# A change to a kernel

A Trainium2 kernel in Tile for eight cores. Each change is traced through the code before it is run; then its result is given, and at the end why.

## The inputs

From the reference program:

~~~python
D_MODEL = 1024
BATCH = 1
SEQ = 512
DEPTH = 1
CHUNK = 64
N_HEADS = 8
HEAD_DIM = 64
D_ATTN = N_HEADS * HEAD_DIM
LEFT_CHUNKS = 8
BAND = (LEFT_CHUNKS + 1) * CHUNK
REL_CLIP = 128
N_REL = 2 * REL_CLIP + 1
D_CONV = D_MODEL // 2
CONV_W = 31
N_BRANCH = 2
D_IN = 2 * D_CONV + 3 * D_ATTN + N_BRANCH * D_MODEL
PEER_HEADS = 8
PEER_NKEYS = 128
PEER_N = PEER_NKEYS * PEER_NKEYS
PEER_DQ = 256
PEER_DH = PEER_DQ // 2
PEER_TOPK = 16
PEER_BLOCK = 128
EPS = 1e-6
NEG_INF = -1e30
kernel_name = 'hybrid_conv_chunkattn_peer_adaln'
_drawn_inputs = setup_float32
def setup_float32(seed: int = 0) -> dict:
    key = jax.random.key(0)
    ks = jax.random.split(key, 24)
    f32 = jnp.float32
    def nrm(k, shape, scale):
        return jax.random.normal(k, shape, f32) * scale
    L, D = DEPTH, D_MODEL
    return {
        'x': nrm(ks[0], (BATCH, SEQ, D), 1.0),
        'c': nrm(ks[1], (BATCH, D), 1.0),
        'w_ada': nrm(ks[2], (L, D, 6 * D), 0.5 * D ** -0.5),
        'b_ada': nrm(ks[3], (L, 6 * D), 0.02),
        'norm1_g': 1.0 + nrm(ks[4], (L, D), 0.1),
        'norm2_g': 1.0 + nrm(ks[5], (L, D), 0.1),
        'w_in': nrm(ks[6], (L, D, D_IN), D ** -0.5),
        'conv_dw': nrm(ks[7], (L, CONV_W, D_CONV), CONV_W ** -0.5),
        'conv_b': nrm(ks[8], (L, D_CONV), 0.02),
        'conv_ln_g': 1.0 + nrm(ks[9], (L, D_CONV), 0.1),
        'conv_ln_b': nrm(ks[10], (L, D_CONV), 0.02),
        'w_conv_out': nrm(ks[11], (L, D_CONV, D), D_CONV ** -0.5),
        'q_norm_g': 1.0 + nrm(ks[12], (L, HEAD_DIM), 0.1),
        'k_norm_g': 1.0 + nrm(ks[13], (L, HEAD_DIM), 0.1),
        'rel_bias': nrm(ks[14], (L, N_HEADS, N_REL), 0.5),
        'w_attn_out': nrm(ks[15], (L, D_ATTN, D), D_ATTN ** -0.5),
        'w_out': nrm(ks[16], (L, D, D), D ** -0.5),
        'peer_wq': nrm(ks[17], (L, D, PEER_HEADS * PEER_DQ), D ** -0.5),
        'peer_keys': nrm(ks[18], (L, PEER_HEADS, 2, PEER_NKEYS, PEER_DH), PEER_DH ** -0.5),
        'peer_u': nrm(ks[19], (L, PEER_N, D), D ** -0.5),
        'peer_v': nrm(ks[20], (L, PEER_N, D), PEER_HEADS ** -0.5),
    }
def setup_float32(seed=0):
    import zlib
    import numpy as np
    out = dict(_drawn_inputs(seed))
    spreads = {}
    factors = {'b_ada': 4.096,
     'norm1_g': 4.14,
     'norm2_g': 2.697,
     'conv_b': 8.0,
     'conv_ln_g': 4.216,
     'conv_ln_b': 23.077,
     'q_norm_g': 8.0,
     'k_norm_g': 8.0,
     'rel_bias': 4.995}
    for name, (base, spread) in spreads.items():
        noise = np.random.default_rng([zlib.crc32(name.encode()), seed]).standard_normal(out[name].shape)
        drawn = base * np.exp(spread * noise) if base else spread * noise
        out[name] = __import__('jax').numpy.asarray(drawn.astype(out[name].dtype))
    for name, factor in factors.items():
        out[name] = (out[name] * factor).astype(out[name].dtype)
    return out
def setup_inputs():
    return {k: jnp.asarray(v).astype(jnp.bfloat16) for k, v in setup_float32(0).items()}
~~~

## The kernel

This version passes the check below. Parts that the changes do not touch are left out, as marked.

~~~python
from concourse import mybir
import concourse.bass as bass
from concourse.masks import make_identity
BF = mybir.dt.bfloat16
F32 = mybir.dt.float32
U32 = mybir.dt.uint32
ALU = mybir.AluOpType
AF = mybir.ActivationFunctionType
AX = mybir.AxisListType
EN = mybir.EngineType
GROUPS = [list(range(8))]
EPS = 1e-6
NEG = -3.0e38
def input_shard_spec():
    eight = ("core_a", "core_b", "hbm")
    return {
        "peer_u": (None, eight, None),
        "peer_v": (None, eight, None),
    }
def kernel(tc, ins, outs):
    nc = tc.nc
    V, S, T, P, Q = nc.vector, nc.scalar, nc.tensor, nc.gpsimd, nc.sync
    def exchange(dst, src, **kw):
        red = "reduce" in kw
        with tc.collective(replica_groups=GROUPS, shared_outs=[dst], shared_ins=[src] if red else [], sems=1) as cc:
            (r,) = cc.sems
            inc = cc.remote_dma_broadcast_einops(dst, src, remote_sem=r, **kw)
            cc.wait_inc(r, inc, acquire=[dst], acquire_for_writing=[src] if red else [])
    def exchanges(*parts):
        with tc.collective(replica_groups=GROUPS, shared_outs=[p[0] for p in parts], sems=len(parts)) as cc:
            incs = []
            for (dst, src, kw), r in zip(parts, cc.sems):
                incs.append((r, cc.remote_dma_broadcast_einops(dst, src, remote_sem=r, **kw), dst))
            for r, inc, dst in incs:
                cc.wait_inc(r, inc, acquire=[dst])
    x, w_in = ins["x"], ins["w_in"]
    with tc.sbuf_pool(name="const", bufs=1) as cst, tc.sbuf_pool(name="big", bufs=1) as big, \
            tc.psum_pool(name="ps", bufs=8) as psp, tc.tile_pool(name="dr", bufs=1, space=bass.MemoryType.DRAM) as drp, \
            tc.manual_schedule(engines={EN.PE, EN.Activation, EN.DVE, EN.SP, EN.Pool}):
        def bank(dt=F32):
            return psp.tile([128, 512] if dt == F32 else [128, 1024], dt, tag="b", name="b")
        wa = big.tile([128, 16384], BF, tag="r1", name="xa")
        xt = wa[:, 6144:10240].rearrange("p (t n) -> p t n", t=4)
        wab = wa[:, 10240:12288].rearrange("p (b n) -> p b n", b=8)
        wqkv = wa[:, 12288:13824].rearrange("p (b n) -> p b n", b=8)
        wgt = wa[:, 13824:15872].rearrange("p (b n) -> p b n", b=8)
        wad = [wa[:, 0:2048].rearrange("p (b n) -> p b n", b=8), wa[:, 2048:6144].rearrange("p (b n) -> p b n", b=8)]
        ust = big.tile([128, 16, 1024], BF, tag="r2", name="ust")
        wy = big.tile([128, 16, 1024], BF, tag="wv", name="wy")
        wco, wao, wot = wy[:, 0:4, :], wy[:, 4:8, :], wy[:, 8:16, :]
        wqh = cst.tile([128, 8, 256], BF, name="wqh")
        keyT = cst.tile([128, 2, 128], BF, name="keyT")
        fr = tc.sbuf_pool(name="front", bufs=1)
        frp = fr.__enter__()
        ccol = frp.tile([128, 8], BF, name="ccol")
        S.dma_start(out=ccol[:], in_=ins["c"][0, :].rearrange("(p b) -> p b", b=8))
        epst = cst.tile([128, 1], F32, name="epst")
        V.memset(epst[:], EPS)
        dmy = cst.tile([128, 1], F32, name="dmy")
        S.activation(out=dmy[:], in_=epst[:], func=AF.Tanh)
        S.dma_start(out=xt[:, 2, :], in_=x[0, 256:384, :])
        brows = frp.tile([72, 128], BF, name="brows")
        rows_of = lambda n: ins[n][0, :].rearrange("(b p) -> b p", p=128)
        S.dma_start(out=brows[0:48, :], in_=rows_of("b_ada"))
        S.dma_start(out=brows[48:56, :], in_=rows_of("norm1_g"))
        ident = cst.tile([128, 128], BF, name="ident")
        make_identity(nc, ident[:])
        rb = frp.tile([1, 257], BF, name="rb")
        P.dma_start(out=rb[:], in_=ins["rel_bias"][0, bass.ds(nc.gpsimd.partition_id(), 1), :])
        flip = cst.tile([128, 128], BF, name="flip")
        P.memset(flip[:], 0.0)
        P.affine_select(out=flip[:], in_=flip[:], compare_op=ALU.not_equal, fill=1.0, base=-127,
                        pattern=[[1, 128]], channel_multiplier=1)
        cw = frp.tile([16, 2, 64], BF, name="cw")
        P.memset(cw[:], 0.0)
        def load_x(t):
            Q.dma_start(out=xt[:, t, :], in_=x[0, 128 * t:128 * t + 128, :])
        def load_ada(h):
            w = 256 + 256 * h
            Q.dma_start(out=wad[h], in_=ins["w_ada"][0, :, bass.ds(pid * w + 2048 * h, w)].rearrange("(p b) n -> p b n", b=8))
        load_x(0)
        load_x(1)
        pid = nc.sync.partition_id()
        load_ada(0)
        load_x(3)
        Q.dma_start(out=cw[0:15, :, :], in_=ins["conv_dw"][0, 0:30, bass.ds(pid * 64, 64)].rearrange("(a b) c -> a b c", b=2))
        Q.dma_start(out=cw[15:16, 0, :], in_=ins["conv_dw"][0, 30:31, bass.ds(pid * 64, 64)])
        def wcol(dst, base, n):
            Q.dma_start(out=dst, in_=w_in[0, :, bass.ds(pid * n + base, n)].rearrange("(b p) n -> p b n", p=128))
        for j in range(2):
            wcol(wqkv[:, :, 64 * j:64 * j + 64], 1024 + 512 * j, 64)
        qkg = frp.tile([128, 2, 64], BF, name="qkg")
        for j, n in enumerate(("q_norm_g", "k_norm_g")):
            P.dma_start(out=qkg[:, j, :], in_=ins[n][0:1, :].to_broadcast([128, 64]))
        P.dma_start(out=brows[56:64, :], in_=rows_of("norm2_g"))
        P.dma_start(out=brows[64:68, :], in_=rows_of("conv_ln_g"))
        P.dma_start(out=brows[68:72, :], in_=rows_of("conv_ln_b"))
        cbrow = frp.tile([1, 64], BF, name="cbrow")
        xo = frp.tile([64, 1024], BF, name="xo")
        kst = frp.tile([128, 2, 128], BF, name="kst")
        def loads_a():
            wcol(wqkv[:, :, 128:192], 2048, 64)
            for j in range(4):
                wcol(wab[:, :, 64 * j:64 * j + 64], 512 * (j // 2), 64)
            Q.dma_start(out=fdr[:], in_=frow[:])
            for j in range(2):
                wcol(wgt[:, :, 128 * j:128 * j + 128], 2560 + 1024 * j, 128)
            fap = fdr[:]
            Q.dma_start(out=mb[:], in_=bass.AP(fap.tensor, fap.offset, [[1, 128], [1, 512]]))
            load_ada(1)
            Q.dma_start(out=cbrow[:], in_=ins["conv_b"][0:1, bass.ds(pid * 64, 64)])
            load_u(0)
            Q.dma_start(out=wao, in_=ins["w_attn_out"][0].rearrange("(b p) n -> p b n", p=128))
            Q.dma_start(out=wco, in_=ins["w_conv_out"][0].rearrange("(b p) n -> p b n", p=128))
            for t in range(4):
                Q.dma_start(out=xo[16 * t:16 * t + 16, :], in_=x[0, bass.ds(pid * 16 + 128 * t, 16), :])
            half_wot(0)
        def half_wot(z):
            Q.dma_start(out=wot[:, 4 * z:4 * z + 4, :], in_=ins["w_out"][0, 512 * z:512 * z + 512, :].rearrange("(b p) n -> p b n", p=128))
        def load_u(g):
            Q.dma_start(out=ust[:, 4 * g:4 * g + 4, :],
                        in_=ins["peer_u"][0, 512 * g:512 * g + 512, :].rearrange("(i j) d -> j i d", j=128))
        def loads_b():
            load_u(1)
            load_u(2)
            Q.dma_start(out=wqh[:], in_=ins["peer_wq"][0, :, bass.ds(pid * 256, 256)].rearrange("(b p) n -> p b n", p=128))
            Q.dma_start(out=kst[:], in_=ins["peer_keys"][0, bass.ds(pid, 1)].rearrange("h z k d -> k (h z) d"))
            load_u(3)
        identf = cst.tile([128, 128], F32, name="identf")
        V.tensor_copy(out=identf[:], in_=ident[:])
        onesf = cst.tile([128, 128], F32, name="onesf")
        V.memset(onesf[:], 1.0)
        onesb = cst.tile([128, 128], BF, name="onesb")
        V.memset(onesb[:], 1.0)
        meanb = cst.tile([128, 128], BF, name="meanb")
        V.memset(meanb[:], 1.0 / 1024)
        mhalf = cst.tile([128, 1], F32, name="mhalf")
        V.memset(mhalf[:], -0.5)
        cf = frp.tile([128, 3, 8], F32, name="cf")
        chl = frp.tile([128, 8, 2], BF, name="chl")
        S.activation(out=cf[:, 0, :], in_=ccol[:], func=AF.Tanh, scale=0.5)
        S.activation(out=dmy[:], in_=epst[:], func=AF.Sqrt)
        V.scalar_tensor_tensor(out=cf[:, 1, :], in0=cf[:, 0, :], scalar=1.0, in1=ccol[:], op0=ALU.add, op1=ALU.mult)
        V.tensor_scalar(out=cf[:, 2, :], in0=cf[:, 1, :], scalar1=0.5, scalar2=None, op0=ALU.mult)
        V.tensor_copy(out=chl[:, :, 0], in_=cf[:, 2, :])
        V.tensor_tensor(out=chl[:, :, 1], in0=cf[:, 2, :], in1=chl[:, :, 0], op=ALU.subtract)
        fdr = drp.tile([1, 640], BF, name="fdr")
        mb = frp.tile([128, 512], BF, name="mb")
        frow = frp.tile([1, 640], BF, name="frow")
        def bias_row():
            V.tensor_copy(out=frow[:, 0:384], in_=rb[:, 256:257].to_broadcast([1, 384]))
            pc, pf = bank(BF), bank()
            rc = frp.tile([128, 2], BF, name="rc")
            for k in range(2):
                T.transpose(pc[:, 2 * k:2 * k + 1], rb[:, 128 - 128 * k:256 - 128 * k], ident[0:1, 0:1])
            V.tensor_copy(out=rc[:], in_=pc[:, 0:4].rearrange("p (a b) -> p a b", b=2)[:, :, 0])
            for k in range(2):
                T.matmul(pf[0:1, 128 * k:128 * k + 128], lhsT=rc[:, k:k + 1], rhs=flip[:], start=True, stop=True)
            V.tensor_copy(out=frow[:, 384:640], in_=pf[0:1, 0:256])
        f1 = tc.sbuf_pool(name="f1", bufs=1)
        f1p = f1.__enter__()
        ss = frp.tile([128, 4], F32, name="ss")
        rs = frp.tile([128, 2, 4], F32, name="rs")
        rh = frp.tile([128, 4], BF, name="rh")
        junk = f1p.tile([128, 1024], BF, tag="rsb", name="junk")
        dg = f1p.tile([128, 8, 128], BF, tag="dg", name="dg")
        xT = ust[:, 8:12, :].rearrange("p i d -> p (i d)").rearrange("p (b l) -> p b l", b=8)
        def turn_x(t, copy):
            pt = bank(BF)
            for b in range(8):
                T.transpose(pt[:, 128 * b:128 * b + 128], xt[:, t, 128 * b:128 * b + 128], ident[:])
            copy(out=xT[:, :, 128 * t:128 * t + 128], in_=pt[:].rearrange("p (b l) -> p b l", b=8))
        def square(t):
            S.activation(out=junk[:], in_=xt[:, t, :], func=AF.Square, accum_out=ss[:, t:t + 1])
        def modcols(h):
            n = 2 + 2 * h
            pm = bank()
            for k in range(n):
                for b in range(8):
                    T.matmul(pm[:, 2 * k:2 * k + 2], lhsT=wad[h][:, b, 128 * k:128 * k + 128], rhs=chl[:, b, :], start=b == 0, stop=b == 7)
            mc = frp.tile([128, n], F32, name="mc%d" % h)
            V.tensor_reduce(out=mc[:], in_=pm[:, 0:2 * n].rearrange("p (k z) -> p k z", z=2), axis=AX.X, op=ALU.add)
            return mc
        square(0)
        square(2)
        V.scalar_tensor_tensor(out=wa[:, 2048:3072], in0=xt[:, 1, :], scalar=1.0, in1=xt[:, 1, :], op0=ALU.mult, op1=ALU.mult, accum_out=ss[:, 1:2])
        turn_x(0, V.tensor_copy)
        turn_x(1, V.tensor_copy)
        mc = modcols(0)
        modx = cst.tile([128, 8, 2], F32, name="modx")
        exchange(modx[:], mc[:], repeat="R p f -> S p R f")
        V.tensor_copy(out=wqkv[0:1, 0, 128:129], in_=mc[0:1, 0:1])
        turn_x(2, V.tensor_copy)
        square(3)
        S.activation(out=rs[:, 0, :], in_=ss[:], func=AF.Sqrt, scale=1.0 / 1024, bias=epst[:])
        pt = bank(BF)
        T.transpose(pt[:, 0:72], brows[:], ident[0:72, 0:72])
        bc = cst.tile([128, 72], F32, name="bc")
        V.tensor_copy(out=bc[:], in_=pt[:, 0:72])
        bias_row()
        loads_a()
        turn_x(3, S.copy)
        id2 = frp.tile([128, 64], BF, name="id2")
        P.tensor_tensor(out=id2[:], in0=ident[:, 0:64], in1=ident[:, 64:128], op=ALU.add)
        dtap = frp.tile([128, 16, 64], BF, name="dtap")
        mod = cst.tile([128, 48], F32, name="mod")
        a1 = cst.tile([128, 8], F32, name="a1")
        V.reciprocal(out=rs[:, 0, :], in_=rs[:, 0, :])
        V.tensor_copy(out=rh[:], in_=rs[:, 0, :])
        V.tensor_tensor(out=rs[:, 1, :], in0=rs[:, 0, :], in1=rh[:], op=ALU.subtract)
        P.tensor_tensor(out=dg[:], in0=ident[:].unsqueeze(1).to_broadcast([128, 8, 128]),
                        in1=rs[:].rearrange("p z t -> p (z t)").unsqueeze(2).to_broadcast([128, 8, 128]), op=ALU.mult)
        V.tensor_tensor(out=mod[:, 0:16], in0=modx[:].rearrange("p r f -> p (r f)"), in1=bc[:, 0:16], op=ALU.add)
        V.scalar_tensor_tensor(out=a1[:], in0=mod[:, 8:16], scalar=1.0, in1=bc[:, 48:56], op0=ALU.add, op1=ALU.mult)
        qk = frp.tile([128, 4, 128], F32, name="qk")
        vv = frp.tile([128, 4, 64], BF, name="vv")
        hh = f1p.tile([128, 8, 512], BF, name="hh")
        with tc.sbuf_pool(name="hp", bufs=1) as hp:
            whi = hp.tile([128, 8, 192], BF, name="whi")
            wlo = hp.tile([128, 8, 128], BF, name="wlo")
            shl = hp.tile([128, 2, 8], BF, name="shl")
            rbs = hp.tile([128, 512], F32, name="rbs")
            prb, pbi = bank(), bank()
            pq = [bank() for _ in range(4)]
            def wide(b):
                xs = hp.tile([128, 512], F32, name="xs", bufs=3)
                if b in (5, 7):
                    P.tensor_tensor(out=xs[:], in0=xT[:, b, :], in1=rbs[:], op=ALU.mult)
                else:
                    V.tensor_tensor(out=xs[:], in0=xT[:, b, :], in1=prb[:], op=ALU.mult)
                S.activation(out=hh[:, b, :], in_=xs[:], func=AF.Identity, scale=a1[:, b:b + 1], bias=mod[:, b:b + 1])
            for b in range(8):
                S.activation(out=whi[:, b, :], in_=wqkv[:, b, :], func=AF.Copy, scale=a1[:, b:b + 1])
            for b in range(8):
                V.scalar_tensor_tensor(out=wlo[:, b, :], in0=wqkv[:, b, 0:128], scalar=a1[:, b:b + 1], in1=whi[:, b, 0:128], op0=ALU.mult, op1=ALU.subtract)
                if b == 1:
                    V.tensor_copy(out=shl[:, 0, :], in_=mod[:, 0:8])
                    V.tensor_tensor(out=shl[:, 1, :], in0=mod[:, 0:8], in1=shl[:, 0, :], op=ALU.subtract)
                for t in range(4):
                    T.matmul(pq[t][:, 0:192], lhsT=xT[:, b, 128 * t:128 * t + 128], rhs=whi[:, b, :], start=b == 0, stop=False)
                    T.matmul(pq[t][:, 0:128], lhsT=xT[:, b, 128 * t:128 * t + 128], rhs=wlo[:, b, :], start=False, stop=b == 7)
                if b == 3:
                    for t in range(4):
                        for z in range(2):
                            T.matmul(prb[:, 128 * t:128 * t + 128], lhsT=onesb[:], rhs=dg[:, 4 * z + t, :], start=z == 0, stop=z == 1)
                    S.copy(out=rbs[:], in_=prb[:])
                if b == 5:
                    for c in range(8):
                        for z in range(2):
                            T.matmul(pbi[:, 0:192], lhsT=shl[:, z, c:c + 1].to_broadcast([128, 128]), rhs=wqkv[:, c, :],
                                     start=c == 0 and z == 0, stop=c == 7 and z == 1)
            for b in range(8):
                wide(b)
            bis = hp.tile([128, 192], F32, name="bis")
            V.tensor_copy(out=bis[:], in_=pbi[:, 0:192])
            for t in range(4):
                V.scalar_tensor_tensor(out=qk[:, t, :], in0=pq[t][:, 0:128], scalar=rs[:, 0, t:t + 1], in1=bis[:, 0:128], op0=ALU.mult, op1=ALU.add)
            for t in range(4):
                V.scalar_tensor_tensor(out=vv[:, t, :], in0=pq[t][:, 128:192], scalar=rs[:, 0, t:t + 1], in1=bis[:, 128:192], op0=ALU.mult, op1=ALU.add)
            pt = bank(BF)
            T.transpose(pt[:, 0:16], cw[:].rearrange("a b c -> a (b c)"), ident[0:16, 0:16])
            wtap = frp.tile([128, 16], F32, name="wtap")
            S.mul(out=wtap[:], in_=pt[:, 0:16], mul=0.5)
        ssq = frp.tile([128, 8], F32, name="ssq")
        sq = f1p.tile([128, 8, 64], F32, tag="rsb", name="sq")
        for t in range(2):
            for a in range(2):
                S.activation(out=sq[:, 2 * t + a, :], in_=qk[:, t, 64 * a:64 * a + 64], func=AF.Square, accum_out=ssq[:, 2 * t + a:2 * t + a + 1])
        V.memset(mb[64:128, 448:512], -1.0e30)
        P.tensor_tensor(out=dtap[:], in0=id2[:].unsqueeze(1).to_broadcast([128, 16, 64]),
                        in1=wtap[:].unsqueeze(2).to_broadcast([128, 16, 64]), op=ALU.mult)
        iom = cst.tile([128, 128, 16], BF, name="iom")
        a2 = cst.tile([128, 8], F32, name="a2")
        ga1 = cst.tile([128, 8], F32, name="ga1")
# ... lines 275 to 281 left out
        V.tensor_tensor(out=sq[:, 4:8, :], in0=qk8[:, 4:8, :], in1=qk8[:, 4:8, :], op=ALU.mult)
        V.tensor_reduce(out=ssq[:, 4:8], in_=sq[:, 4:8, :], axis=AX.X, op=ALU.add)
        rq = f2p.tile([128, 4, 2], F32, name="rq")
        S.activation(out=rq[:].rearrange("p t a -> p (t a)"), in_=ssq[:], func=AF.Sqrt, scale=1.0 / 64, bias=epst[:])
        gq = f2p.tile([128, 64], F32, name="gq")
        V.scalar_tensor_tensor(out=gq[:], in0=qkg[:, 0, :], scalar=0.125, in1=qkg[:, 1, :], op0=ALU.mult, op1=ALU.mult)
        V.reciprocal(out=rq[:], in_=rq[:])
        u2 = frp.tile([128, 544], BF, name="u2")
        P.memset(u2[:], 0.0)
        tb = f1p.tile([128, 512], F32, tag="dg", name="tb")
        tb1 = f2p.tile([64, 512], F32, name="tb1")
        ta = f2p.tile([64, 512], F32, name="ta")
        S.activation(out=tb[:], in_=pab[1][:], func=AF.Tanh, scale=0.5)
        S.activation(out=tb1[:], in_=tb[0:64, :], func=AF.Identity, bias=onesf[0:64, 0:1])
        S.copy(out=ta[:], in_=pab[0][0:64, :])
        qn = f2p.tile([128, 2, 4, 64], F32, name="qn")
        hl5 = f2p.tile([128, 4, 5, 64], BF, name="hl5")
        qk4 = qk[:].rearrange("p t (a d) -> p t a d", a=2)
        P.tensor_tensor(out=qn[:, 0], in0=qk4[:, :, 0, :], in1=rq[:, :, 0:1].to_broadcast([128, 4, 64]), op=ALU.mult)
        P.tensor_copy(out=hl5[:, :, 0, :], in_=qn[:, 0])
        P.tensor_tensor(out=hl5[:, :, 1, :], in0=qn[:, 0], in1=hl5[:, :, 0, :], op=ALU.subtract)
        V.tensor_tensor(out=qn[:, 1], in0=qk4[:, :, 1, :], in1=gq[:].unsqueeze(1).to_broadcast([128, 4, 64]), op=ALU.mult)
        V.tensor_tensor(out=qn[:, 1], in0=qn[:, 1], in1=rq[:, :, 1:2].to_broadcast([128, 4, 64]), op=ALU.mult)
        V.tensor_copy(out=hl5[:, :, 2, :], in_=qn[:, 1])
        V.tensor_copy(out=hl5[:, :, 3, :], in_=hl5[:, :, 2, :])
        V.tensor_tensor(out=hl5[:, :, 4, :], in0=qn[:, 1], in1=hl5[:, :, 2, :], op=ALU.subtract)
        V.scalar_tensor_tensor(out=u2[64:128, 29:541], in0=tb[64:128, :], scalar=1.0, in1=pab[0][64:128, :], op0=ALU.add, op1=ALU.mult)
        gs = frp.tile([128, 2, 512], BF, name="gs")
        def gate(j):
            pg = bank()
            for b in range(8):
                T.matmul(pg[:], lhsT=wgt[:, b, 128 * j:128 * j + 128], rhs=hh[:, b, :], start=b == 0, stop=b == 7)
            S.activation(out=gs[:, j, :].rearrange("p (s t k) -> p s t k", s=8, t=4),
                         in_=pg[:].rearrange("p (t s k) -> p s t k", t=4, s=8), func=AF.Tanh, scale=0.5)
        gate(0)
        mc2 = modcols(1)
        modx2 = cst.tile([128, 8, 4], F32, name="modx2")
        P.tensor_tensor(out=u2[0:64, 30:542], in0=tb1[:], in1=ta[:], op=ALU.mult)
        P.iota(iom[:], pattern=[[1, 128], [0, 16]], base=0, channel_multiplier=0, allow_small_or_imprecise_dtypes=True)
        qkT = f2p.tile([128, 3, 512], BF, name="qkT")
        for j in (1, 2, 0):
            w = 64 if j == 2 else 128
            pt = bank(BF)
            for t in range(4):
                T.transpose(pt[0:w, 128 * t:128 * t + 128], hl5[:, t, 2 * j:2 * j + w // 64, :].rearrange("p a d -> p (a d)"), ident[:])
            (S.copy if j == 2 else V.tensor_copy)(out=qkT[0:w, j, :], in_=pt[0:w, 0:512])
        ut = big.tile([128, 8, 16, 128], BF, tag="ut", name="ut")
        ublk = iter(range(16))
        def turned():
            i = next(ublk)
            pu = bank(BF)
            for b in range(8):
                T.transpose(pu[:, 128 * b:128 * b + 128], ust[:, i, 128 * b:128 * b + 128], ident[:])
            return i, pu
        def settle(p, e):
            i, pu = p
            (V.tensor_copy if e == "v" else S.copy)(out=ut[:, :, i, :], in_=pu[:].rearrange("p (b e) -> p b e", b=8))
        gr = frp.tile([128, 8, 2, 64], BF, name="gr")
        send = frp.tile([128, 2, 4, 64], BF, name="send")
        recv = frp.tile([64, 2, 8, 64], BF, name="recv")
        pr = wa[:, 0:2048].rearrange("p (t n) -> p t n", t=4)
        st = f2p.tile([128, 4, 3], F32, name="st")
        pcv = bank()
        def conv(t):
            for p in range(16):
                T.matmul(pcv[:, 64 * t:64 * t + 64], lhsT=u2[:, 128 * t + 2 * p:128 * t + 2 * p + 128], rhs=dtap[:, p, :], start=p == 0, stop=False)
            T.matmul(pcv[:, 64 * t:64 * t + 64], lhsT=onesb[0:1, :], rhs=cbrow[:], start=False, stop=True)
        conv(0)
        def score(t):
            n = 128 * t + 128
            psc = bank()
            T.matmul(psc[:, 0:n], lhsT=qkT[:, 0, 128 * t:n], rhs=qkT[:, 1, 0:n], start=True, stop=False)
            T.matmul(psc[:, 0:n], lhsT=qkT[0:64, 0, 128 * t:n], rhs=qkT[0:64, 2, 0:n], start=False, stop=False)
            T.matmul(psc[:, 0:n], lhsT=flip[:], rhs=mb[:, 512 - n:512], start=False, stop=True)
            V.tensor_reduce(out=st[:, t, 0:1], in_=psc[:, 0:n], axis=AX.X, op=ALU.max, negate=True)
            S.activation(out=pr[:, t, 0:n], in_=psc[:, 0:n], func=AF.Exp, bias=st[:, t, 0:1], accum_out=st[:, t, 1:2])
        pT = wa[:, 6144:8192].rearrange("p (t k n) -> p t k n", t=4, k=4)
        def turn(t):
            pt = bank(BF)
            for k in range(t + 1):
                T.transpose(pt[:, 128 * k:128 * k + 128], pr[:, t, 128 * k:128 * k + 128], ident[:])
            V.tensor_copy(out=pT[:, t, 0:t + 1, :], in_=pt[:, 0:128 * t + 128].rearrange("p (k q) -> p k q", q=128))
        for t in range(4):
            score(t)
# ... lines 366 to 369 left out
        conv(3)
        S.copy(out=send[:, 1], in_=pcv[:, 0:256].rearrange("p (t c) -> p t c", t=4))
        turn(2)
        turn(3)
# ... lines 374 to 377 left out
        V.reciprocal(out=st[:, :, 2], in_=st[:, :, 1])
        V.tensor_tensor(out=send[:, 0], in0=po[:, 0:256].rearrange("p (t c) -> p t c", t=4),
                        in1=st[:, :, 2:3].to_broadcast([128, 4, 64]), op=ALU.mult)
        gate(1)
        both = tc.collective(replica_groups=GROUPS, shared_outs=[modx2[:], recv[:, 1], recv[:, 0], gr[:]], sems=4)
        cc = both.__enter__()
        a2a = "R (S k) t c -> S (t k) R c"
        incs = [cc.remote_dma_broadcast_einops(modx2[:], mc2[:], remote_sem=cc.sems[0], repeat="R p f -> S p R f")]
        for z in (1, 0):
            incs.append(cc.remote_dma_broadcast_einops(recv[:, z], send[:, z], remote_sem=cc.sems[2 - z], rearrange=a2a))
        P.tensor_copy(out=wot[0:1, 4, 0:1], in_=send[0:1, 0, 0, 0:1])
        half_wot(1)
        cc.wait_inc(cc.sems[1], incs[1], acquire=[recv[:, 1]])
        f2.__exit__(None, None, None)
        f1.__exit__(None, None, None)
        f2 = tc.sbuf_pool(name="f3", bufs=1, reuse_waits="tile")
        f2p = f2.__enter__()
        bns = f2p.tile([64, 6], F32, name="bns")
        mv = f2p.tile([64, 4], F32, name="mv")
        rc_, ra_ = recv[:, 1].rearrange("p r c -> p (r c)"), recv[:, 0].rearrange("p r c -> p (r c)")
        V.bn_stats(out=bns[:], in_=rc_)
        V.bn_aggr(out=mv[:, 0:2], in_=bns[:])
        P.tensor_scalar(out=mv[:, 2:3], in0=mv[:, 1:2], scalar1=EPS, scalar2=None, op0=ALU.add)
        P.tensor_tensor(out=mv[:, 3:4], in0=mv[:, 2:3], in1=mhalf[0:64, :], op=ALU.pow)
        cc.wait_inc(cc.sems[0], incs[0], acquire=[modx2[:]])
        cc.wait_inc(cc.sems[2], incs[2], acquire=[recv[:, 0]])
        inc = cc.remote_dma_broadcast_einops(gr[:], gs[:], remote_sem=cc.sems[3], rearrange="R p g (S l) -> S p R g l")
        P.tensor_copy(out=ust[0:1, 4, 0:1], in_=gs[0:1, 1, 0:1])
        loads_b()
        cc.wait_inc(cc.sems[3], inc, acquire=[gr[:]])
        both.__exit__(None, None, None)
        x1p = cst.tile([128, 8, 4, 32], F32, name="x1p")
        P.memset(x1p[:], 0.0)
        zc = f2p.tile([64, 512], BF, name="zc")
        pa = bank(BF)
        for j in range(4):
            T.transpose(pa[:, 64 * j:64 * j + 64], ra_[:, 128 * j:128 * j + 128], ident[0:64, 0:64])
        aT = f2p.tile([128, 4, 64], BF, name="aT")
        V.tensor_scalar(out=zc[:], in0=rc_, scalar1=mv[:, 0:1], scalar2=mv[:, 3:4], op0=ALU.subtract, op1=ALU.mult)
        V.tensor_copy(out=aT[:], in_=pa[:, 0:256].rearrange("p (j l) -> p j l", j=4))
        pz = bank(BF)
        for j in range(4):
            T.transpose(pz[:, 64 * j:64 * j + 64], zc[:, 128 * j:128 * j + 128], ident[0:64, 0:64])
        pya, pyc = bank(), bank()
        for d in range(8):
            for j in range(4):
                T.matmul(pya[:, 64 * d:64 * d + 64], lhsT=wao[:, j, 128 * d:128 * d + 128], rhs=aT[:, j, :], start=j == 0, stop=j == 3)
        pt = bank(BF)
        for b in range(8):
            T.transpose(pt[:, 64 * b:64 * b + 64], xo[:, 128 * b:128 * b + 128], ident[0:64, 0:64])
        pus = [turned() for _ in range(2)]
        lnb = lambda z: bc[:, 64 + 4 * z:68 + 4 * z].unsqueeze(2).to_broadcast([128, 4, 64])
        tz = f2p.tile([128, 4, 64], F32, name="tz")
        vz = f2p.tile([128, 4, 64], F32, name="vz")
        V.tensor_tensor(out=vz[:], in0=pz[:, 0:256].rearrange("p (j l) -> p j l", j=4), in1=lnb(0), op=ALU.mult)
        V.tensor_tensor(out=vz[:], in0=vz[:], in1=lnb(1), op=ALU.add)
        S.activation(out=tz[:], in_=vz[:], func=AF.Tanh, scale=0.5)
        yT = f2p.tile([128, 4, 64], BF, name="yT")
        V.scalar_tensor_tensor(out=yT[:], in0=tz[:], scalar=1.0, in1=vz[:], op0=ALU.add, op1=ALU.mult)
# ... lines 437 to 439 left out
        m1 = f2p.tile([128, 8, 64], F32, name="m1")
        m2 = f2p.tile([128, 8, 64], F32, name="m2")
        mg = f2p.tile([128, 8, 64], BF, name="mg")
        v8 = lambda t: t[:, 0:512].rearrange("p (d l) -> p d l", d=8)
        V.scalar_tensor_tensor(out=m2[:], in0=gr[:, :, 1, :], scalar=1.0, in1=v8(pya), op0=ALU.add, op1=ALU.mult)
        V.scalar_tensor_tensor(out=m1[:], in0=gr[:, :, 0, :], scalar=1.0, in1=v8(pyc), op0=ALU.add, op1=ALU.mult)
        V.scalar_tensor_tensor(out=mg[:], in0=m1[:], scalar=0.5, in1=m2[:], op0=ALU.mult, op1=ALU.add)
        settle(pus.pop(0), "s")
        S.activation(out=dmy[:], in_=epst[:], func=AF.Sqrt)
        xoT = f2p.tile([128, 8, 64], F32, name="xoT")
        S.copy(out=xoT[:], in_=pt[:, 0:512].rearrange("p (b l) -> p b l", b=8))
        settle(pus.pop(0), "s")
        pus = [turned() for _ in range(2)]
        settle(pus.pop(0), "s")
        V.tensor_tensor(out=mod[:, 16:48], in0=modx2[:].rearrange("p r f -> p (r f)"), in1=bc[:, 16:48], op=ALU.add)
        V.scalar_tensor_tensor(out=a2[:], in0=mod[:, 32:40], scalar=1.0, in1=bc[:, 56:64], op0=ALU.add, op1=ALU.mult)
        V.tensor_scalar(out=ga1[:], in0=mod[:, 16:24], scalar1=0.5, scalar2=None, op0=ALU.mult)
        gah = f2p.tile([128, 8], BF, name="gah")
        gal = f2p.tile([128, 8], F32, name="gal")
        V.tensor_copy(out=gah[:], in_=mod[:, 40:48])
        V.tensor_tensor(out=gal[:], in0=mod[:, 40:48], in1=gah[:], op=ALU.subtract)
        dga = f2p.tile([128, 2, 8, 128], BF, name="dga")
        for z, g in enumerate((gah, gal)):
            P.tensor_tensor(out=dga[:, z], in0=ident[:].unsqueeze(1).to_broadcast([128, 8, 128]),
                            in1=g[:].unsqueeze(2).to_broadcast([128, 8, 128]), op=ALU.mult)
        pw = [bank(), bank()]
        for d in range(8):
            for j in range(8):
                T.matmul(pw[d // 4][:, 64 * (d % 4):64 * (d % 4) + 64], lhsT=wot[:, j, 128 * d:128 * d + 128], rhs=mg[:, j, :], start=j == 0, stop=j == 7)
        x1T = f2p.tile([128, 8, 64], F32, name="x1T")
        bch = lambda t, n: t[:, 4 * n:4 * n + 4].unsqueeze(2).to_broadcast([128, 4, 64])
        s1 = f2p.tile([128, 8, 64], BF, name="s1")
        for n in range(2):
            h = slice(4 * n, 4 * n + 4)
            V.tensor_tensor(out=m1[:, h], in0=pw[n][:, 0:256].rearrange("p (d l) -> p d l", d=4), in1=bch(ga1, n), op=ALU.mult)
            V.tensor_tensor(out=x1T[:, h], in0=m1[:, h], in1=xoT[:, h], op=ALU.add)
            S.activation(out=s1[:, h], in_=x1T[:, h], func=AF.Square)
        pus += [turned() for _ in range(2)]
        pss = bank()
# ... lines 479 to 482 left out
        r2 = f2p.tile([128, 64], F32, name="r2")
        S.activation(out=r2[:], in_=pss[:, 0:64], func=AF.Sqrt, bias=epst[:])
        while pus:
            settle(pus.pop(0), "s")
        V.reciprocal(out=r2[:], in_=r2[:])
        h2 = cst.tile([128, 8, 64], BF, name="h2")
        h2a = cst.tile([128, 2, 8, 4, 64], BF, name="h2a")
        for n in range(2):
            h = slice(4 * n, 4 * n + 4)
            V.tensor_tensor(out=m1[:, h], in0=m2[:, h], in1=r2[:].unsqueeze(1).to_broadcast([128, 4, 64]), op=ALU.mult)
            V.tensor_tensor(out=h2[:, h], in0=m1[:, h], in1=mod[:, 24 + 4 * n:28 + 4 * n].unsqueeze(2).to_broadcast([128, 4, 64]), op=ALU.add)
        exchanges(*[(h2a[:, n].rearrange("p r b l -> p r (b l)"), h2[:, 4 * n:4 * n + 4].rearrange("p b l -> p (b l)"),
                     {"repeat": "R p f -> S p R f"}) for n in range(2)])
        P.tensor_copy(out=x1p[:, :, :, 0:16], in_=x1T[:].rearrange("p d (t k) -> p d t k", t=4))
        ga2 = cst.tile([128, 1024], F32, name="ga2")
# ... lines 498 to 503 left out
        for j in range(2):
            T.transpose(pk[:, 128 * j:128 * j + 128], kst[:, j, :], ident[:])
        V.tensor_copy(out=keyT[:], in_=pk[:, 0:256].rearrange("p (a b) -> p a b", a=2))
        for e in "vsvsvsvsvsvs":
            i = next(ublk, None)
            if i is None:
                break
            pu = bank(BF)
            for b in range(8):
                T.transpose(pu[:, 128 * b:128 * b + 128], ust[:, i, 128 * b:128 * b + 128], ident[:])
            settle((i, pu), e)
        S.activation(out=dmy[:], in_=epst[:], func=AF.Gelu)
        f2.__exit__(None, None, None)
        fr.__exit__(None, None, None)
        with tc.sbuf_pool(name="ex", bufs=1, reuse_waits="tile") as ex, tc.sbuf_pool(name="lp", bufs=1, reuse_waits="tile") as lp:
            vt = big.tile([128, 16, 1024], BF, tag="wv", name="vt")
# ... lines 520 to 524 left out
            qT = ex.tile([128, 2, 512], BF, name="qT")
# ... lines 526 to 530 left out
            x1k = ex.tile([128, 1024], F32, name="x1k")
# ... lines 532 to 537 left out
            for g in range(2):
                ps = bank()
                for t in (2 * g, 2 * g + 1):
                    for z in range(2):
                        c = 256 * (t % 2) + 128 * z
                        T.matmul(ps[:, c:c + 128], lhsT=qT[:, z, 128 * t:128 * t + 128], rhs=keyT[:, z, :], start=True, stop=True)
                psc.append(ps)
            r2t = big.tile([128, 2, 8192], BF, tag="r2", name="r2t")
            A = r2t[:, 0].rearrange("p (i t) -> p i t", i=16)
            oh = r2t[:, 1].rearrange("p (a z n k) -> p a z n k", a=2, z=2, n=128)
            xw = big.tile([128, 2, 4, 8, 16, 16], BF, tag="r1", name="xw")
            def act(i):
                pa = bank()
                for b in range(8):
                    T.matmul(pa[:], lhsT=ut[:, b, i, :], rhs=h2t[b], start=b == 0, stop=b == 7)
                S.activation(out=A[:, i, :], in_=pa[:], func=AF.Gelu)
            rows = [(0, 1, 16), (1, 1, 8), (2, 1, 5), (3, 1, 4), (4, 1, 3), (5, 3, 2), (8, 8, 1)]
            stm = ex.tile([128, 16, 16], BF, name="stm")
            dsm = ex.tile([128, 16, 16], BF, name="dsm")
# ... lines 557 to 563 left out
            def route(tiles, mid):
                nt = len(tiles)
                m = 2 * nt
                sv = lp.tile([128, m, 16], F32, name="sv")
                si = lp.tile([128, m, 16], U32, name="si")
                ws_ = [lp.tile([128, 128], F32, name="wk%d" % j, bufs=1) for j in range(m)]
# ... lines 570 to 581 left out
                cand = lp.tile([128, nt, 50], F32, name="cand")
# ... lines 583 to 589 left out
                sf = lp.tile([128, m, 16], BF, name="sf")
                P.tensor_copy(out=sf[:], in_=si[:])
                sf4 = sf[:].rearrange("p (h z) a -> p h z a", z=2)
                dl = lp.tile([128, nt, 16], BF, name="dl")
                P.tensor_copy(out=dl[:, :, 0:1], in_=sf4[:, :, 0, 0:1])
                P.tensor_tensor(out=dl[:, :, 1:16], in0=sf4[:, :, 0, 1:16], in1=sf4[:, :, 0, 0:15], op=ALU.subtract)
                dlm = lp.tile([128, nt, 16, 16], BF, name="dlm")
                P.tensor_copy(out=dlm[:], in_=dl[:].unsqueeze(3).to_broadcast([128, nt, 16, 16]))
                sfm = lp.tile([128, nt, 16, 16], BF, name="sfm")
                P.tensor_copy(out=sfm[:], in_=sf4[:, :, 1, :].unsqueeze(3).to_broadcast([128, nt, 16, 16]))
                top = lp.tile([128, nt, 16], F32, name="top")
                ti = lp.tile([128, nt, 16], U32, name="ti")
                wc = lp.tile([128, nt, 50], F32, name="wc")
# ... lines 603 to 608 left out
                e = lp.tile([128, nt, 16], F32, name="e")
                es = lp.tile([128, 2, nt], F32, name="es")
# ... lines 611 to 617 left out
                L = lp.tile([128, nt, 3, 16], BF, name="L")
                tf = lp.tile([128, nt, 16], BF, name="tf")
                V.tensor_copy(out=tf[:], in_=ti[:])
                g4 = [128, nt, 16, 16]
                ge = lp.tile(g4, BF, name="ge")
                pd = lp.tile(g4, BF, name="pd")
                bk = lp.tile([128, nt, 16], BF, name="bk")
# ... lines 625 to 640 left out
                lr = lp.tile([16 * nt, 8, 48], BF, name="lr")
                exchange(lr[:], L[:].rearrange("p t q c -> p t (q c)"), rearrange="R (S k) t f -> S (t k) R f")
                return lr
            def lists(tiles, lr):
                n = 16 * len(tiles)
                pl = bank(BF)
                ls = lp.tile([n, 3, 8, 16], BF, name="ls")
                V.tensor_copy(out=ls[:], in_=lr[:].rearrange("p r (q c) -> p q r c", q=3))
                for q in range(3):
                    T.transpose(pl[:, n * q:n * q + n], ls[:, q].rearrange("p r c -> p (r c)"), ident[0:n, 0:n])
                lt = lp.tile([128, 3, n], BF, name="lt")
                V.tensor_copy(out=lt[:], in_=pl[:, 0:3 * n].rearrange("p (q l) -> p q l", q=3))
                return lt
            def onehots(t, lt, c):
                oi, oj = oh[:, t % 2, 0], oh[:, t % 2, 1]
                mid = lambda q: lt[:, q, 16 * c:16 * c + 16].unsqueeze(1).to_broadcast([128, 128, 16])
                V.tensor_tensor(out=oj, in0=iom[:], in1=mid(1), op=ALU.is_equal)
                V.tensor_tensor(out=oi, in0=iom[:], in1=mid(0), op=ALU.is_equal)
                V.tensor_tensor(out=oi, in0=oi, in1=mid(2), op=ALU.mult)
            def spread(t):
                oi, oj = oh[:, t % 2, 0], oh[:, t % 2, 1]
                for g in range(4):
                    pw = bank()
                    for q in range(4):
                        k = 4 * g + q
                        T.matmul(pw[:, 128 * q:128 * q + 128], lhsT=oj[:, :, k], rhs=oi[:, :, k], start=True, stop=True)
                    S.copy(out=xw[:, 0, t, :, :, 4 * g:4 * g + 4], in_=pw[:].rearrange("p (t c i) -> p c i t", t=4, c=8))
                f = lambda a: a.rearrange("p r i l -> p r (i l)")
                exchange(f(xw[:, 1, t]), f(xw[:, 0, t]), rearrange="R p S f -> S p R f")
            def gated(t):
                av = A[:, :, 128 * t:128 * t + 128].rearrange("p i (r k) -> p i r k", r=8)
                V.tensor_tensor(out=av, in0=av, in1=xw[:, 1, t].rearrange("p r i k -> p i r k"), op=ALU.mult)
            red = ex.tile([128, 1024], BF, name="red")
            fib = ex.tile([128, 1024], BF, name="fib")
            own = lambda a, t: a[32 * t:32 * t + 16, :]
            def down(t, n):
                acc = bank()
                for i in range(16):
                    T.matmul(acc[:], lhsT=A[:, i, 128 * t:128 * t + 128], rhs=vt[:, i, 512 * n:512 * n + 512], start=i == 0, stop=i == 15)
                return acc
            def reduced(t, accs, cols):
                part = lp.tile([128, 1024], BF, name="part", bufs=2)
                for c, acc in zip(cols, accs):
                    V.tensor_tensor(out=part[:, c:c + 512], in0=acc[:], in1=ga2[:, c:c + 512], op=ALU.mult)
                c = slice(cols[0], cols[-1] + 512)
                exchange(own(red, t)[:, c], part[:, c], reduce="R (S k) d -> S k d", op=ALU.add)
            def final(t, c0=0, c1=1024):
                c = slice(c0, c1)
                V.tensor_tensor(out=own(fib, t)[:, c], in0=own(red, t)[:, c], in1=own(x1k, t)[:, c], op=ALU.add)
                ev = every[32 * t:32 * t + 16, :, c]
                exchange(ev, own(fib, t)[:, c], repeat="R p f -> S p R f")
                Q.dma_start(out=outs[0][0, 128 * t:128 * t + 128, c].rearrange("(r k) d -> k r d", r=8), in_=ev)
# ... lines 693 to 697 left out
            every = big.tile([128, 8, 1024], BF, tag="ut", name="every")
# ... lines 699 to 725 left out
            part = lp.tile([128, 1024], BF, name="part", bufs=2)
# ... lines 727 to 756 left out
~~~

## The check

Each version is built for the chip and then run in the instruction-level simulator with its race detector on. The run must end, and the outputs must be finite and agree with the reference within bounds. A version can fail by a data race, a semaphore race, a deadlock, NaN or inf, wrong values, a read of memory that it has not written, or a refusal by the build. The simulator fills memory that was never written with NaN and refuses most reads of bytes that still belong to an earlier tile. Tile gives a tile its slot at its first write; tiles of one tag take their slots in the order in which the code first writes them, while other ready work may be reordered; a deadlock over slots is found when the kernel is built.

## Change 1, to the kernel above

~~~diff
--- before.py
+++ after.py
@@ -59,7 +59,8 @@
         dmy = cst.tile([128, 1], F32, name="dmy")
         S.activation(out=dmy[:], in_=epst[:], func=AF.Tanh)
         S.dma_start(out=xt[:, 2, :], in_=x[0, 256:384, :])
-        brows = frp.tile([72, 128], BF, name="brows")
+        brows = frp.tile([56, 128], BF, name="brows")
+        brows2 = frp.tile([16, 128], BF, name="brows2")
         rows_of = lambda n: ins[n][0, :].rearrange("(b p) -> b p", p=128)
         S.dma_start(out=brows[0:48, :], in_=rows_of("b_ada"))
         S.dma_start(out=brows[48:56, :], in_=rows_of("norm1_g"))
@@ -92,9 +93,9 @@
         qkg = frp.tile([128, 2, 64], BF, name="qkg")
         for j, n in enumerate(("q_norm_g", "k_norm_g")):
             P.dma_start(out=qkg[:, j, :], in_=ins[n][0:1, :].to_broadcast([128, 64]))
-        P.dma_start(out=brows[56:64, :], in_=rows_of("norm2_g"))
-        P.dma_start(out=brows[64:68, :], in_=rows_of("conv_ln_g"))
-        P.dma_start(out=brows[68:72, :], in_=rows_of("conv_ln_b"))
+        P.dma_start(out=brows2[0:8, :], in_=rows_of("norm2_g"))
+        P.dma_start(out=brows2[8:12, :], in_=rows_of("conv_ln_g"))
+        P.dma_start(out=brows2[12:16, :], in_=rows_of("conv_ln_b"))
         cbrow = frp.tile([1, 64], BF, name="cbrow")
         xo = frp.tile([64, 1024], BF, name="xo")
         kst = frp.tile([128, 2, 128], BF, name="kst")
@@ -102,30 +103,30 @@
             wcol(wqkv[:, :, 128:192], 2048, 64)
             for j in range(4):
                 wcol(wab[:, :, 64 * j:64 * j + 64], 512 * (j // 2), 64)
-            Q.dma_start(out=fdr[:], in_=frow[:])
             for j in range(2):
                 wcol(wgt[:, :, 128 * j:128 * j + 128], 2560 + 1024 * j, 128)
-            fap = fdr[:]
-            Q.dma_start(out=mb[:], in_=bass.AP(fap.tensor, fap.offset, [[1, 128], [1, 512]]))
             load_ada(1)
+            Q.dma_start(out=fdr[:], in_=frow[:])
             Q.dma_start(out=cbrow[:], in_=ins["conv_b"][0:1, bass.ds(pid * 64, 64)])
             load_u(0)
             Q.dma_start(out=wao, in_=ins["w_attn_out"][0].rearrange("(b p) n -> p b n", p=128))
             Q.dma_start(out=wco, in_=ins["w_conv_out"][0].rearrange("(b p) n -> p b n", p=128))
             for t in range(4):
                 Q.dma_start(out=xo[16 * t:16 * t + 16, :], in_=x[0, bass.ds(pid * 16 + 128 * t, 16), :])
+            fap = fdr[:]
+            Q.dma_start(out=mb[:], in_=bass.AP(fap.tensor, fap.offset, [[1, 128], [1, 512]]))
             half_wot(0)
+            half_wot(1)
         def half_wot(z):
             Q.dma_start(out=wot[:, 4 * z:4 * z + 4, :], in_=ins["w_out"][0, 512 * z:512 * z + 512, :].rearrange("(b p) n -> p b n", p=128))
         def load_u(g):
             Q.dma_start(out=ust[:, 4 * g:4 * g + 4, :],
                         in_=ins["peer_u"][0, 512 * g:512 * g + 512, :].rearrange("(i j) d -> j i d", j=128))
         def loads_b():
-            load_u(1)
             load_u(2)
+            load_u(3)
             Q.dma_start(out=wqh[:], in_=ins["peer_wq"][0, :, bass.ds(pid * 256, 256)].rearrange("(b p) n -> p b n", p=128))
             Q.dma_start(out=kst[:], in_=ins["peer_keys"][0, bass.ds(pid, 1)].rearrange("h z k d -> k (h z) d"))
-            load_u(3)
         identf = cst.tile([128, 128], F32, name="identf")
         V.tensor_copy(out=identf[:], in_=ident[:])
         onesf = cst.tile([128, 128], F32, name="onesf")
@@ -147,15 +148,18 @@
         fdr = drp.tile([1, 640], BF, name="fdr")
         mb = frp.tile([128, 512], BF, name="mb")
         frow = frp.tile([1, 640], BF, name="frow")
-        def bias_row():
-            V.tensor_copy(out=frow[:, 0:384], in_=rb[:, 256:257].to_broadcast([1, 384]))
-            pc, pf = bank(BF), bank()
-            rc = frp.tile([128, 2], BF, name="rc")
+        rc = frp.tile([128, 2], BF, name="rc")
+        def bias_cols():
+            pc = bank(BF)
             for k in range(2):
                 T.transpose(pc[:, 2 * k:2 * k + 1], rb[:, 128 - 128 * k:256 - 128 * k], ident[0:1, 0:1])
+            return pc
+        def bias_row(pc):
+            pf = bank()
             V.tensor_copy(out=rc[:], in_=pc[:, 0:4].rearrange("p (a b) -> p a b", b=2)[:, :, 0])
             for k in range(2):
                 T.matmul(pf[0:1, 128 * k:128 * k + 128], lhsT=rc[:, k:k + 1], rhs=flip[:], start=True, stop=True)
+            V.tensor_copy(out=frow[:, 0:384], in_=rb[:, 256:257].to_broadcast([1, 384]))
             V.tensor_copy(out=frow[:, 384:640], in_=pf[0:1, 0:256])
         f1 = tc.sbuf_pool(name="f1", bufs=1)
         f1p = f1.__enter__()
@@ -194,12 +198,13 @@
         square(3)
         S.activation(out=rs[:, 0, :], in_=ss[:], func=AF.Sqrt, scale=1.0 / 1024, bias=epst[:])
         pt = bank(BF)
-        T.transpose(pt[:, 0:72], brows[:], ident[0:72, 0:72])
+        T.transpose(pt[:, 0:56], brows[:], ident[0:56, 0:56])
         bc = cst.tile([128, 72], F32, name="bc")
-        V.tensor_copy(out=bc[:], in_=pt[:, 0:72])
-        bias_row()
-        loads_a()
+        V.tensor_copy(out=bc[:, 0:56], in_=pt[:, 0:56])
         turn_x(3, S.copy)
+        pdm = bank()
+        for k in range(4):
+            T.matmul(pdm[:], lhsT=ident[:], rhs=xt[:, 0, 0:512], start=True, stop=True)
         id2 = frp.tile([128, 64], BF, name="id2")
         P.tensor_tensor(out=id2[:], in0=ident[:, 0:64], in1=ident[:, 64:128], op=ALU.add)
         dtap = frp.tile([128, 16, 64], BF, name="dtap")
@@ -230,8 +235,7 @@
                     V.tensor_tensor(out=xs[:], in0=xT[:, b, :], in1=prb[:], op=ALU.mult)
                 S.activation(out=hh[:, b, :], in_=xs[:], func=AF.Identity, scale=a1[:, b:b + 1], bias=mod[:, b:b + 1])
             for b in range(8):
-                S.activation(out=whi[:, b, :], in_=wqkv[:, b, :], func=AF.Copy, scale=a1[:, b:b + 1])
-            for b in range(8):
+                V.tensor_scalar(out=whi[:, b, :], in0=wqkv[:, b, :], scalar1=a1[:, b:b + 1], scalar2=None, op0=ALU.mult)
                 V.scalar_tensor_tensor(out=wlo[:, b, :], in0=wqkv[:, b, 0:128], scalar=a1[:, b:b + 1], in1=whi[:, b, 0:128], op0=ALU.mult, op1=ALU.subtract)
                 if b == 1:
                     V.tensor_copy(out=shl[:, 0, :], in_=mod[:, 0:8])
@@ -239,17 +243,19 @@
                 for t in range(4):
                     T.matmul(pq[t][:, 0:192], lhsT=xT[:, b, 128 * t:128 * t + 128], rhs=whi[:, b, :], start=b == 0, stop=False)
                     T.matmul(pq[t][:, 0:128], lhsT=xT[:, b, 128 * t:128 * t + 128], rhs=wlo[:, b, :], start=False, stop=b == 7)
-                if b == 3:
+                if b == 1:
                     for t in range(4):
                         for z in range(2):
                             T.matmul(prb[:, 128 * t:128 * t + 128], lhsT=onesb[:], rhs=dg[:, 4 * z + t, :], start=z == 0, stop=z == 1)
                     S.copy(out=rbs[:], in_=prb[:])
+                if b >= 4:
+                    wide(b - 4)
                 if b == 5:
                     for c in range(8):
                         for z in range(2):
                             T.matmul(pbi[:, 0:192], lhsT=shl[:, z, c:c + 1].to_broadcast([128, 128]), rhs=wqkv[:, c, :],
                                      start=c == 0 and z == 0, stop=c == 7 and z == 1)
-            for b in range(8):
+            for b in range(4, 8):
                 wide(b)
             bis = hp.tile([128, 192], F32, name="bis")
             V.tensor_copy(out=bis[:], in_=pbi[:, 0:192])
@@ -257,7 +263,12 @@
                 V.scalar_tensor_tensor(out=qk[:, t, :], in0=pq[t][:, 0:128], scalar=rs[:, 0, t:t + 1], in1=bis[:, 0:128], op0=ALU.mult, op1=ALU.add)
             for t in range(4):
                 V.scalar_tensor_tensor(out=vv[:, t, :], in0=pq[t][:, 128:192], scalar=rs[:, 0, t:t + 1], in1=bis[:, 128:192], op0=ALU.mult, op1=ALU.add)
+            pc = bias_cols()
+            bias_row(pc)
+            loads_a()
             pt = bank(BF)
+            T.transpose(pt[:, 64:80], brows2[:], ident[0:16, 0:16])
+            V.tensor_copy(out=bc[:, 56:72], in_=pt[:, 64:80])
             T.transpose(pt[:, 0:16], cw[:].rearrange("a b c -> a (b c)"), ident[0:16, 0:16])
             wtap = frp.tile([128, 16], F32, name="wtap")
             S.mul(out=wtap[:], in_=pt[:, 0:16], mul=0.5)
@@ -385,8 +396,8 @@
         incs = [cc.remote_dma_broadcast_einops(modx2[:], mc2[:], remote_sem=cc.sems[0], repeat="R p f -> S p R f")]
         for z in (1, 0):
             incs.append(cc.remote_dma_broadcast_einops(recv[:, z], send[:, z], remote_sem=cc.sems[2 - z], rearrange=a2a))
-        P.tensor_copy(out=wot[0:1, 4, 0:1], in_=send[0:1, 0, 0, 0:1])
-        half_wot(1)
+        P.tensor_copy(out=ust[0:1, 4, 0:1], in_=send[0:1, 0, 0, 0:1])
+        load_u(1)
         cc.wait_inc(cc.sems[1], incs[1], acquire=[recv[:, 1]])
         f2.__exit__(None, None, None)
         f1.__exit__(None, None, None)
@@ -402,7 +413,7 @@
         cc.wait_inc(cc.sems[0], incs[0], acquire=[modx2[:]])
         cc.wait_inc(cc.sems[2], incs[2], acquire=[recv[:, 0]])
         inc = cc.remote_dma_broadcast_einops(gr[:], gs[:], remote_sem=cc.sems[3], rearrange="R p g (S l) -> S p R g l")
-        P.tensor_copy(out=ust[0:1, 4, 0:1], in_=gs[0:1, 1, 0:1])
+        P.tensor_copy(out=ust[0:1, 8, 0:1], in_=gs[0:1, 1, 0:1])
         loads_b()
         cc.wait_inc(cc.sems[3], inc, acquire=[gr[:]])
         both.__exit__(None, None, None)
~~~

### Trace

1. The diff, hunk by hunk.
 - `brows` shrinks to [56,128]; a new `brows2` [16,128] takes norm2_g and the two conv_ln vectors.
 - The Pool DMAs are retargeted to `brows2[0:8]`, `[8:12]`, `[12:16]`.
 - `loads_a`: the `fdr` store and `mb` load move later, and `half_wot(1)` joins. `loads_b`: `load_u(1)` leaves and `load_u(3)` moves up.
 - `bias_row` splits into `bias_cols` and `bias_row(pc)`, with `rc` hoisted.
 - The transpose of `brows` has 56 columns and `bc[:, 0:56]` is written. `bias_row()` and `loads_a()` leave this place, and a `pdm` bank gets four matmuls.
 - `whi` moves from the Scalar engine to Vector, inside the b loop. `prb` is filled at b == 1. `wide(b - 4)` runs for b >= 4, and the tail loop covers 4 to 7.
 - After the `vv` loop come `bias_cols`, `bias_row` and `loads_a()`, then the `brows2` transpose into `pt[:, 64:80]` and a copy to `bc[:, 56:72]`.
 - In the collective, the gating copy targets `ust[0:1, 4, 0:1]`, followed by `load_u(1)`; later the copy targets `ust[0:1, 8, 0:1]`.

2. `brows2`: rows 8 + 4 + 4 = 16 are all written, and `ident[0:16, 0:16]` matches 16 input partitions. The outputs are 16 bf16 columns, an even unit-step run starting at byte 128. The Trainium skill's PSUM page says a 2-byte transpose writes pairs as whole words, which an even aligned run satisfies. Does anything read `bc[:, 56:72]` before the late copy? `a1` reads `bc[:, 48:56]` and `mod[:, 0:16]` reads `bc[:, 0:16]`, both within 0:56. The printed readers of 56:72 are `a2` and `lnb`, which stand later. Lines 275 to 281 are left out but also stand after the copy. This closes.

3. The second transpose writes `pt[:, 0:16]` while Vector reads `pt[:, 64:80]` in the same bank. Tile serialises accesses of two engines to one bank within a tensor, so the PE transpose and the Vector copy are ordered. No collision follows.

4. PSUM slots, with eight bufs. In first-write order: the bank of `turn_x(3)`, `pdm`, `pq[0..3]`, `prb` (b == 1), `pbi` (b == 5), which is eight. Next come `pc`, `pf`, `pt`, which take the slots of `turn_x(3)`, `pdm` and whichever is freed next. The copy of `turn_x(3)` stands before, `pdm` has no reader, and the `pq` readers also stand before `bias_cols()`. No cycle over slots appears here. `pdm` reads `xt[:, 0, 0:512]`, written by `load_x(0)`.

5. The `wide` order: b = 4, 5, 6, 7 run `wide(0)` to `wide(3)`, and the tail runs 4 to 7, so each block is done once. `prb` and `rbs` are written at b == 1, before `wide(0)`. `rbs` is read by Pool at blocks 5 and 7, after `S.copy(out=rbs[:], in_=prb[:])`. Covered.

6. The new operand: `V.tensor_scalar(out=whi[:, b, :], in0=wqkv[:, b, :], scalar1=a1[:, b:b + 1], ...)`. It has one SBUF tensor, a [128,1] fp32 scalar and a bf16 output, which is legal. Its width is the full row of `wqkv`: `wa[:, 12288:13824]` is 1536 columns over 8 blocks, so 192 each. Who writes columns 0 to 191?

7. Writers of `wqkv`. `for j in range(2): wcol(wqkv[:, :, 64 * j:64 * j + 64], 1024 + 512 * j, 64)` writes 0:64 and 64:128. Then `V.tensor_copy(out=wqkv[0:1, 0, 128:129], in_=mc[0:1, 0:1])` writes one element of partition 0, block 0. The remaining V-projection columns come from `wcol(wqkv[:, :, 128:192], 2048, 64)`, which is still the first line of `loads_a`.

8. Where is `loads_a()` called now? Its call before `turn_x(3, S.copy)` is removed. The only call printed stands after both `qk` and `vv` loops, behind the whole b loop. Could the DMA still land first? Tile tracks dependencies in traced order, so the later DMA write becomes a write after the reads of `whi` and `pbi` and has to wait for them. Nothing makes those reads wait for the DMA.

9. First trip, b = 0: Vector reads `wqkv[:, 0, 0:192]`. Columns 0:128 are loaded; columns 128:192 are unwritten, save column 128 of partition 0. The middle trip b = 4 reads `wqkv[:, 4, 128:192]`, unwritten on all partitions, and b = 7 is alike. At b == 5 the `pbi` matmul also reads `rhs=wqkv[:, c, :]` for c = 0..7, all 192 columns.

10. Does an earlier writer cover the bytes through another view of `wa`? `xt` is 6144:10240, `wab` 10240:12288, `wgt` 13824:15872, `wad` 0:6144, and Vector's square of tile 1 goes to 2048:3072. None touches 12288:13824. `wa` is the first tile of tag r1 in a pool with bufs=1, so the bytes hold the simulator's NaN fill. The whole interval from the old call to the b loop is printed, so no hidden line fills it.

11. The effect: `whi[:, b, 128:192]` rests on unwritten bytes, `pq[t][:, 128:192]` follows, and so do `vv` and the attention output. The query and key columns are untouched, since they use 0:128.

12. The remaining places. `frow` is fully written by `bias_row` (0:384 and 384:640) before its store, and `fdr` is stored before `mb` is loaded. The `mb` memset is traced after that load, so Tile orders it. `half_wot(1)` fills `wot[:, 4:8]` of `wy`, which no earlier printed line uses. `load_u(1)` writes `ust[:, 4:8]`, apart from `xT` in `ust[:, 8:12]`; `load_u(2)` overwrites `xT` in `loads_b`, after its readers in the projections. Groups 0 to 3 are each loaded once. `wgt`, `wab` and `wad[1]` have their printed uses after `loads_a`, so only `wqkv` loses its writer.

13. Weighing: the read of `wqkv[:, b, 128:192]` ahead of its load is certain on every schedule and comes at the first trip of the b loop. NaN could only come as a consequence of it, so the unwritten read ranks first. The forecast is a failure for a read of memory that was never written, with NaN as the nearest alternative label.

Verdict before the run: it reads memory that it has not written, or goes out of bounds (chance of passing: 3 in 100).

### Result

The version read memory that it had not written, or went out of bounds.

~~~text
concourse.bass_interp.WorkerFailure: Worker process crashed during simulation: 3 (exit code 1), 4 (exit code 1), 5 (exit code 1), 7 (exit code 1)
Worker 3 raised RuntimeError: Attempt to read data for sbuf tensor xa_107 (id: 6) accessed memory that's partially uninitialized
(The other workers' errors are in this exception's `raised`, and on stderr.)
~~~

## Trying a fix

Steps 7 to 9 found this: the message's "xa" is `wa`, and its partially uninitialized bytes are `wqkv[:, :, 128:192]`, whose `wcol` moved behind the b loop with `loads_a()`. Only that load must return to the old call's place, after the `mc` gating copy; the other loads may stay late.

~~~diff
--- before.py
+++ after.py
@@ -101,5 +101,4 @@
         kst = frp.tile([128, 2, 128], BF, name="kst")
         def loads_a():
-            wcol(wqkv[:, :, 128:192], 2048, 64)
             for j in range(4):
                 wcol(wab[:, :, 64 * j:64 * j + 64], 512 * (j // 2), 64)
@@ -202,4 +201,5 @@
         bc = cst.tile([128, 72], F32, name="bc")
         V.tensor_copy(out=bc[:, 0:56], in_=pt[:, 0:56])
+        wcol(wqkv[:, :, 128:192], 2048, 64)
         turn_x(3, S.copy)
         pdm = bank()
~~~

The load is now traced before `whi` and `pbi` read all 192 columns, so both wait for it. It needs only the `mc` copy before it and adds no tile or PSUM bank. The printed uses of `wab`, `wgt`, `wad[1]` and `mb` stand after `loads_a()`. The remaining risk is a hidden second fault in the moved loads, the early `wide` calls or the left-out lines; none shows in the printed code. Chance of passing: 88 in 100.

The patched version passed the check.

The run confirms that issuing this one `wcol` ahead of the b loop cures the unwritten read; the patched version was not run on a chip. The late `loads_a()` call and its other loads stay, so only this load's move is given up. By the code, directly after the one-element `mc` copy would serve too. The forecast's "printed uses of `wab`" is wrong: its reader lies in left-out lines. No run tested the other hunks alone.

## Why change 1 failed

The rule, that memory must be written before it is read, comes from the check and the message. Before the change, the `loads_a()` call ahead of `turn_x(3, S.copy)` protected these reads. By the code a chip would also be harmed (not run): the V projection would use whatever bytes SBUF held.

The trace in hindsight. Steps 7 to 9 decided it, and they hold.

Step 12 errs in "`wgt`, `wab` and `wad[1]` have their printed uses after `loads_a`": `wab` has no printed use beyond its definition and its load, so its reader lies in lines left out. The `gate` and `modcols(1)` uses of `wgt` and `wad[1]` are printed.

The patched version passes with the split `brows2`, the late `bias_row(pc)`, the bank order and the moved `load_u(1)` and `half_wot(1)` still in place. The check found no second fault behind the first.

To carry over. When a call that groups many loads is moved later, match each load in it, down to the column range, against the first instruction that reads those bytes; a neighbouring slice loaded elsewhere does not cover them.
